# A change to a kernel

A Trainium2 kernel in Tile for eight cores. Each change is traced through the code before it is run; then its result is given, and at the end why.

## The inputs

From the reference program:

~~~python
D_MODEL = 2048
BATCH = 1
SEQ = 256
DEPTH = 1
CHUNK = 64
EPS = 1e-6
SSM_D_INNER = 2048
SSM_HEAD_DIM = 64
SSM_HEADS = SSM_D_INNER // SSM_HEAD_DIM
SSM_GROUPS = 4
SSM_HEADS_PER_GROUP = SSM_HEADS // SSM_GROUPS
SSM_STATE = 128
SSM_CONV = 4
SSD_CHUNK = 64
SSM_CONV_DIM = SSM_D_INNER + 2 * SSM_GROUPS * SSM_STATE
ATTN_HEADS = 16
ATTN_HEAD_DIM = 128
ATTN_D = ATTN_HEADS * ATTN_HEAD_DIM
IDX_HEADS = 16
IDX_HEAD_DIM = 64
TOPK_MAX = 256
ATTN_SCALE = ATTN_HEAD_DIM ** -0.5
IDX_SCALE = (IDX_HEAD_DIM ** -0.5) * (IDX_HEADS ** -0.5)
N_BRANCHES = 2
IN_SPLITS = (
    SSM_D_INNER,
    SSM_CONV_DIM,
    SSM_HEADS,
    ATTN_D,
    ATTN_D,
    ATTN_D,
    ATTN_D,
    IDX_HEADS * IDX_HEAD_DIM,
    IDX_HEAD_DIM,
    IDX_HEADS,
    N_BRANCHES * D_MODEL,
)
D_IN = sum(IN_SPLITS)
BRANCH_IN = SSM_D_INNER + ATTN_D
kernel_name = "hybrid_ssd_dsa_gated_block"
_drawn_inputs = setup_float32
def setup_float32(seed: int = 0) -> dict:
    key = jax.random.key(0)
    ks = jax.random.split(key, 14)
    f32 = jnp.float32
    x = jax.random.normal(ks[0], (BATCH, SEQ, D_MODEL), f32)
    w_in = jax.random.normal(ks[1], (DEPTH, D_MODEL, D_IN), f32) * D_MODEL ** -0.5
    conv_w = jax.random.normal(ks[2], (DEPTH, SSM_CONV, SSM_CONV_DIM), f32) * SSM_CONV ** -0.5
    conv_b = jax.random.normal(ks[3], (DEPTH, SSM_CONV_DIM), f32) * 0.02
    dt0 = jnp.exp(jax.random.uniform(ks[4], (DEPTH, SSM_HEADS), f32, np.log(1e-3), np.log(1e-1)))
    dt_bias = dt0 + jnp.log(-jnp.expm1(-dt0))
    a_log = jnp.log(jax.random.uniform(ks[5], (DEPTH, SSM_HEADS), f32, 1.0, 16.0))
    d_skip = 1.0 + 0.1 * jax.random.normal(ks[6], (DEPTH, SSM_HEADS), f32)
    gn_m = 1.0 + 0.02 * jax.random.normal(ks[7], (DEPTH, SSM_D_INNER), f32)
    gate_bias = 0.02 * jax.random.normal(ks[8], (DEPTH, N_BRANCHES * D_MODEL), f32)
    w_branch = jax.random.normal(ks[9], (DEPTH, BRANCH_IN, D_MODEL), f32) * (BRANCH_IN // N_BRANCHES) ** -0.5
    w_out = jax.random.normal(ks[10], (DEPTH, D_MODEL, D_MODEL), f32) * D_MODEL ** -0.5
    norm_in = 1.0 + 0.02 * jax.random.normal(ks[11], (DEPTH, D_MODEL), f32)
    norm_final = 1.0 + 0.02 * jax.random.normal(ks[12], (D_MODEL,), f32)
    return {"x": x, "w_in": w_in, "conv_w": conv_w, "conv_b": conv_b, "dt_bias": dt_bias,
            "a_log": a_log, "d_skip": d_skip, "gn_m": gn_m, "gate_bias": gate_bias,
            "w_branch": w_branch, "w_out": w_out, "norm_in": norm_in, "norm_final": norm_final}
def setup_float32(seed=0):
    import zlib
    import numpy as np
    out = dict(_drawn_inputs(seed))
    spreads = {}
    factors = {'conv_b': 13.696,
     'gn_m': 85.09,
     'gate_bias': 8.0,
     'norm_in': 3.484,
     'norm_final': 24.634,
     'd_skip': 49.142}
    for name, (base, spread) in spreads.items():
        noise = np.random.default_rng([zlib.crc32(name.encode()), seed]).standard_normal(out[name].shape)
        drawn = base * np.exp(spread * noise) if base else spread * noise
        out[name] = __import__('jax').numpy.asarray(drawn.astype(out[name].dtype))
    for name, factor in factors.items():
        out[name] = (out[name] * factor).astype(out[name].dtype)
    return out
def setup_inputs():
    return {k: jnp.asarray(v).astype(jnp.bfloat16) for k, v in setup_float32(0).items()}
~~~

## The kernel

This version passes the check below. Lines that stand in the diff are not repeated here, as marked.

~~~python
from contextlib import ExitStack
import numpy as np
import ml_dtypes
from concourse import mybir, bass
BF = mybir.dt.bfloat16
F32 = mybir.dt.float32
ALU = mybir.AluOpType
ACT = mybir.ActivationFunctionType
AX = mybir.AxisListType
GROUPS = [list(range(8))]
NEG = -1e30
ATTN_SCALE = 128 ** -0.5
SHARD = ("core_a", "core_b", "hbm")
C_Z, C_X, C_B, C_C, C_DT = 0, 2048, 4096, 4608, 5120
C_Q, C_K, C_V, C_GA = 5152, 7200, 9248, 11296
C_QI, C_KI, C_GM, C_GB = 13344, 14368, 14448, 16496
def input_shard_spec():
    return {
        "w_branch": (None, None, SHARD),
        "w_out": (None, None, SHARD),
        "gn_m": (None, SHARD),
        "dt_bias": (None, SHARD),
        "a_log": (None, SHARD),
        "d_skip": (None, SHARD),
        "norm_final": (SHARD,),
    }
# ... lines 27 to 33 stand in the diff
    parts["delta"] = np.zeros((128, 24))
    parts["delta"][np.arange(96), np.arange(96) % 24] = 1
    selh = np.zeros((128, 4, 128))
    for h in range(4):
        for base in (0, 4, 8):
            selh[base + h, h, :] = 1
    parts["selh"] = selh.reshape(128, 512)
    er = np.zeros((128, 4, 4, 24))
    for i in range(4):
        hh, g = divmod(i, 2)
        for r in range(4):
            er[2 * (4 * g + r) + hh, i, r, :] = 1
    parts["er"] = er.reshape(128, 384)
    offs, o = {}, 0
    for k, v in parts.items():
        offs[k] = (o, v.shape[1])
        o += v.shape[1]
    return np.concatenate(list(parts.values()), axis=1).astype(ml_dtypes.bfloat16), offs
def _visible():
    rows = []
    for r in range(8):
        for t in list(range(64 + 8 * r, 72 + 8 * r)) + list(range(128 + 16 * r, 144 + 16 * r)):
            rows.append(np.where(np.arange(256) < (t // 64 + 1) * 64, 0.0, NEG))
    return np.stack(rows).astype(ml_dtypes.bfloat16)
def kernel(tc, ins, outs):
    nc = tc.nc
    x, w_in = ins["x"], ins["w_in"]
    const_np, off = _constants()
    const_d = nc.inline_tensor(const_np, name="consts")
    vis_d = nc.inline_tensor(_visible(), name="vis")
    with ExitStack() as es:
        P = es.enter_context(tc.sbuf_pool(name="sb", bufs=1))
        W = es.enter_context(tc.sbuf_pool(name="wk", bufs=2))
        W8 = es.enter_context(tc.sbuf_pool(name="w8", bufs=10))
        PS = es.enter_context(tc.psum_pool(name="ps", bufs=6))
        PT = es.enter_context(tc.psum_pool(name="pt", bufs=2))
        def ps_tile(shape):
            return PS.tile([128, 512], F32, name="mm")[: shape[0], : shape[1]]
        def tpose(out_dtype):
            t = PT.tile([128, 512], F32, name="tp")[:]
            return t.bitcast(BF) if out_dtype == BF else t
        def w8():
            return W8.tile([128, 16, 256], BF, name="w8")
        qown = P.tile([128, 8, 24], BF, name="qown")
        bcA = P.tile([128, 8, 256], BF, name="bcA")
        bias0 = P.tile([128, 128], BF, name="bias0")
        bias1 = P.tile([128, 256], BF, name="bias1")
        ssall = P.tile([128, 8, 2], F32, name="ssall")
        ymA = P.tile([128, 8, 512], BF, name="ymA")
        yaA = P.tile([128, 8, 512], BF, name="yaA")
        mgA = [[P.tile([128, 8, 128], BF, name=f"mgA{t}{c}") for c in range(2)] for t in range(2)]
        finA = [P.tile([128, 8, 256], BF, name=f"finA{t}") for t in range(2)]
        ssE = [P.tile([128, 17], F32, name=f"ssE{t}") for t in range(2)]
        ssA = [s[:, 0:16].rearrange("p (r o) -> p r o", o=2) for s in ssE]
        t1 = P.tile([128, 2, 2, 128], F32, name="t1")
# ... lines 89 to 100 stand in the diff
            inc = sum(cc.remote_dma_broadcast_einops(dst, src, remote_sem=cc.sems[k], **pat) for dst, src in pairs)
            cc.wait_inc(cc.sems[k], inc, acquire=[dst for dst, _ in pairs])
        pw = PT.tile([128, 512], F32, name="tp")
        for _ in range(6):
            nc.tensor.matmul(pw[:], lhsT=wrm[:, 0:128], rhs=wrm, start=True, stop=True)
        x_sb = w8()[:].rearrange("p (t a) b -> p t (a b)", t=2)
        xv = x[0].rearrange("(t p) d -> p t d", p=128)
# ... lines 108 to 117 stand in the diff
            o, n = off[name]
            return cst[:rows, o:o + n]
        ident = C("ident")
        pid = nc.sync.partition_id()
        wv = w_in[0].rearrange("(k p) c -> p k c", p=128)
        queue = []
        def stream(out, in_):
            d = nc.sync.dma_start(out=out, in_=in_)
            if len(queue) >= 4:
                tc.add_manual_dep(d.ins, queue[-4].ins.name,
                                  mybir.DependencyInfo(mybir.DependencyClass.Sync, mybir.DependencyReason.DATA), reason="loads in flight")
            queue.append(d)
        def load_k(t, src, split):
            step = 16 // split
            for s in range(split):
                stream(t[:, s * step:(s + 1) * step, :], src[:, s * step:(s + 1) * step, :])
# ... lines 134 to 154 stand in the diff
        q.dma_start(out=rows1[0:96, :], in_=ins["conv_w"][0].rearrange("k (b p) -> (k b) p", p=128))
        q.dma_start(out=rows1[96:120, :], in_=ins["conv_b"][0].rearrange("(b p) -> b p", p=128))
        q.dma_start(out=rows2[0:32, :], in_=ins["gate_bias"][0].rearrange("(b p) -> b p", p=128))
        q.dma_start(out=rows2[32:34, :], in_=ins["gn_m"][0].rearrange("(k p) -> k p", p=128))
        hv = P.tile([128, 10], BF, name="hv")
        q.dma_start(out=hv[:, 0:4], in_=ins["dt_bias"][0].partition_broadcast(128))
        q.dma_start(out=hv[:, 4:8], in_=ins["a_log"][0].partition_broadcast(128))
        with nc.allow_non_contiguous_dma(reason="per-head scalars"):
            for h in range(2):
                q.dma_start(out=hv[64 * h:64 * h + 64, 8:10], in_=ins["d_skip"][0].rearrange("(j h) -> h j", h=2)[h].partition_broadcast(64))
# ... lines 165 to 184 stand in the diff
                    nc.tensor.transpose(ps[:, j * 256 + t * 128:j * 256 + (t + 1) * 128],
                                        x_sb[:, t, (4 * c + j) * 128:(4 * c + j + 1) * 128], ident)
            if c == 0:
                psg = tpose(BF)
# ... lines 189 to 215 stand in the diff
                for i in range(2):
                    nc.tensor.matmul(ps[:, t * 128:(t + 1) * 128], lhsT=parts[:, i, t:t + 1].to_broadcast([128, 128]), rhs=ident,
                                     start=i == 0, stop=i == 1)
            return ps
        def proj(w, c0, m, tok0=0, mid=None):
            ps = ps_tile([m, 256 - tok0])
            for k in range(16):
                if k == 8 and mid:
                    mid()
                nc.tensor.matmul(ps, lhsT=w[:, k, c0:c0 + m], rhs=xT[:, k, tok0:], start=k == 0, stop=k == 15)
            return ps
        def proj2(w, mids=()):
            ps = [ps_tile([128, 256]) for _ in range(2)]
            for kq in range(4):
                if kq in mids:
                    mids[kq]()
                for c in range(2):
                    for k in range(4 * kq, 4 * kq + 4):
                        nc.tensor.matmul(ps[c], lhsT=w[:, k, c * 128:(c + 1) * 128], rhs=xT[:, k, :], start=k == 0, stop=k == 15)
            return ps
        def normed_half(ps):
            half = W.tile([128, 256], F32, name="half")
            nc.vector.scalar_tensor_tensor(half[:], ps, 0.5, rb[:], ALU.mult, ALU.mult)
            return half
        def tanh(a):
            th = W.tile([128, 256], F32, name="th")
            nc.scalar.activation(th[:], a, ACT.Tanh)
# ... lines 243 to 276 stand in the diff
            nc.vector.tensor_tensor(u[:, i, 4:260], ps, rb[:], ALU.mult)
# ... lines 278 to 284 stand in the diff
            for i in range(2):
                tap(i, k)
        thx = [tanh(acc[i][:]) for i in range(2)]
        for i in range(2):
            silu_of(cv[i], thx[i], acc[i][:])
        hz, thz = [], []
# ... lines 291 to 296 stand in the diff
            return o
        psQ = proj2(wQ)
        zs = [P.tile([128, 256], F32, name=f"zs{j}") for j in range(2)]
        for j in range(2):
            silu_of(zs[j], thz[j], hz[j][:])
        qT = [qk_drain(psQ[j], ATTN_SCALE, f"qT{j}") for j in range(2)]
        nc.vector.tensor_copy(wM[:, :, 80:84], wM[:, :, bass.ds(pidv * 4 + 80, 4)])
        tri_f = P.tile([128, 128], F32, name="tri_f")
        nc.gpsimd.tensor_copy(tri_f[:], C("tri"))
        psq = proj(wQI, 0, 128, 64)
        qall = P.tile([128, 8, 24], BF, name="qall")
        nc.scalar.copy(qall[:, :, 0:8], psq[:, 0:64].rearrange("p (s f) -> p s f", f=8))
        nc.scalar.copy(qall[:, :, 8:24], psq[:, 64:192].rearrange("p (s f) -> p s f", f=16))
        gather(0, (qown[:], qall[:]), rearrange="R p S f -> S p R f")
        psM = ps_tile([128, 256])
        kw = P.tile([128, 2, 80], BF, name="kw")
        dtx = P.tile([128, 2, 4], F32, name="dtx")
        for t in range(2):
            pm = psM[:, t * 128:t * 128 + 84]
            for k in range(16):
                nc.tensor.matmul(pm, lhsT=xT[:, k, t * 128:(t + 1) * 128], rhs=wM[:, k, 0:84], start=k == 0, stop=k == 15)
        for t in range(2):
            nc.vector.tensor_scalar(kw[:, t, :], psM[:, t * 128:t * 128 + 80], rsd[:, t:t + 1], None, ALU.mult)
        for t in range(2):
            nc.vector.scalar_tensor_tensor(dtx[:, t, :], psM[:, t * 128 + 80:t * 128 + 84], rsd[:, t:t + 1], dtb, ALU.mult, ALU.add)
        dte = P.tile([128, 2, 4], F32, name="dte")
# ... lines 323 to 329 stand in the diff
            for t in range(2):
                nc.tensor.transpose(pkw[0:80, t * 128:(t + 1) * 128], kw[:, t, :], ident)
            nc.vector.tensor_copy(kT[0:64, :], pkw[0:64, 0:256])
            nc.scalar.copy(kT[64:128, :], pkw[0:64, 0:256])
            nc.scalar.copy(wown[:, 0:8], pkw[64:80, bass.ds(pida * 8 + 64, 8)])
            nc.scalar.copy(wown[:, 8:24], pkw[64:80, bass.ds(pida * 16 + 128, 16)])
        psB = proj(wBC, 0, 128, mid=keys)
        selw = P.tile([96, 4, 24], BF, name="selw")
        rel = P.tile([96, 4, 256], BF, name="rel")
        psw = tpose(F32)
        for i in range(4):
            nc.tensor.matmul(psw[0:96, i * 24:(i + 1) * 24], lhsT=C("er", 16)[:, i * 96:(i + 1) * 96], rhs=wown[:], start=True, stop=True)
        prel = []
        for hh in range(2):
            ps = ps_tile([96, 512])
            for g in range(2):
                nc.tensor.matmul(ps[:, g * 256:(g + 1) * 256], lhsT=qown[hh * 64:(hh + 1) * 64, 4 * g:4 * g + 4, :].rearrange("p r t -> p (r t)"),
                                 rhs=kT[hh * 64:(hh + 1) * 64, :], start=True, stop=True)
            prel.append(ps.rearrange("p (g s) -> p g s", g=2))
        conv_in(2, psB)
        nc.vector.tensor_tensor(selw[:], psw[0:96, 0:96].rearrange("p (i t) -> p i t", t=24),
                                C("delta", 96).unsqueeze(1).to_broadcast([96, 4, 24]), ALU.mult)
        for k in range(3):
            tap(2, k)
        for hh in range(2):
            nc.scalar.activation(rel[:, 2 * hh:2 * hh + 2, :], prel[hh], ACT.Relu)
        thb = tanh(acc[2][:])
        psK = [proj(wK, 0, 128)]
        psc = ps_tile([24, 256])
        for i in range(4):
            nc.tensor.matmul(psc, lhsT=selw[:, i, :], rhs=rel[:, i, :], start=i == 0, stop=i == 3)
# ... lines 361 to 366 stand in the diff
            m8 = W.tile([24, 8], F32, name="m8")
            nc.vector.max(m8[:], work[0][:])
            nxt = W.tile([24, 256], F32, name="work")
            nc.vector.match_replace(nxt[:], m8[:], work[0][:], -3e38)
            work[0] = nxt
        dt = P.tile([128, 2, 4], F32, name="dt")
        dta = P.tile([128, 2, 4], F32, name="dta")
        pac = tpose(F32)
        def acum():
            nc.tensor.matmul(pac[:, 0:4], lhsT=tri_f[:], rhs=dta[:, 0, :], start=True, stop=True)
            nc.tensor.matmul(pac[:, 4:8], lhsT=tri_f[:], rhs=dta[:, 1, :], start=True, stop=False)
            nc.tensor.matmul(pac[:, 4:8], lhsT=ones_f[:], rhs=dta[:, 0, :], start=False, stop=True)
        kkT = [qk_drain(psK[0], 1.0, "kT0")]
        top8()
        top8()
        nc.vector.scalar_tensor_tensor(dt[:], dtx[:], 0.0, dte[:], ALU.max, ALU.add)
        nc.vector.scalar_tensor_tensor(dta[:], dt[:], -1.0, aneg[:].unsqueeze(1).to_broadcast([128, 2, 4]), ALU.mult, ALU.mult)
        psK.append(proj(wK, 128, 128))
        vv = P.tile([128, 2, 256], BF, name="vv")
        def v_proj(t, mid):
            ps = ps_tile([128, 256])
            for k in range(16):
                if k == 8:
                    mid()
                nc.tensor.matmul(ps, lhsT=xT[:, k, t * 128:(t + 1) * 128], rhs=wVv[:, k, :], start=k == 0, stop=k == 15)
            return ps
        psV = [v_proj(0, acum)]
        top8()
        a3 = P.tile([128, 2, 3, 4], BF, name="a3")
        pacv = pac[:, 0:8].rearrange("p (t h) -> p t h", t=2)
        nac = P.tile([128, 2, 4], F32, name="nac")
        r1 = P.tile([128, 2, 4], F32, name="r1")
        nc.vector.tensor_copy(a3[:, :, 0, :], pacv)
        nc.vector.tensor_scalar(nac[:], pacv, -1.0, None, ALU.mult)
        nc.vector.tensor_tensor(r1[:], pacv, a3[:, :, 0, :], ALU.subtract)
        kkT.append(qk_drain(psK[1], 1.0, "kT1"))
        nc.vector.tensor_copy(a3[:, :, 1, :], r1[:])
# ... lines 404 to 416 stand in the diff
                    nc.tensor.transpose(pst[:, t * 256 + j * 128:t * 256 + (j + 1) * 128], cv[j][:, t * 128:(t + 1) * 128], ident)
            top8()
            nc.vector.tensor_tensor(xdt[:], pst[:, 0:512].rearrange("p (t h e) -> p t h e", t=2, e=64),
                                    dt[:].unsqueeze(3).to_broadcast([128, 2, 4, 64]), ALU.mult)
        nc.scalar.activation(vv[:, 0, :], psV[0], ACT.Identity, scale=rsd[:, 0:1])
        psV.append(v_proj(1, turn))
        top8()
        BC = P.tile([128, 2, 256], BF, name="BC")
        nc.scalar.copy(BC[:], bcA[:, bass.ds((pida // 2) * 2, 2), :])
        nc.scalar.activation(vv[:, 1, :], psV[1], ACT.Identity, scale=rsd[:, 1:2])
        pcb = ps_tile([128, 384])
        nc.tensor.matmul(pcb[:, 0:256], lhsT=BC[:, 0, 0:128], rhs=BC[:, 1, :], start=True, stop=True)
        nc.tensor.matmul(pcb[:, 256:384], lhsT=BC[:, 0, 128:256], rhs=BC[:, 1, 128:256], start=True, stop=True)
        cbs = P.tile([128, 384], F32, name="cbs")
# ... lines 431 to 437 stand in the diff
            nc.tensor.matmul(pd[:, 256:384], lhsT=ident, rhs=C("negm"), start=False, stop=True)
            dec = P.tile([128, 384], F32, name=f"dec{h}")
            nc.scalar.activation(dec[:, 0:256], pd[:, 0:256], ACT.Exp, bias=nac[:, 0, h:h + 1])
            nc.scalar.activation(dec[:, 256:384], pd[:, 256:384], ACT.Exp, bias=nac[:, 1, h:h + 1])
            return dec
        MT = []
        def weigh(dec, eng):
            m = P.tile([128, 384], BF, name=f"MT{len(MT)}")
            eng.tensor_tensor(m[:], dec[:], cbs[:], ALU.mult)
# ... lines 447 to 453 stand in the diff
        gather(2, (bias0[64:128, :], mb[0:8, 0:128]), (bias1[:], mb[8:24, :]), repeat="R p f -> S (R p) f")
        yz, sq = [], []
        def ssd_out(j):
            py = ps_tile([128, 256])
            for hh in range(2):
                h = 2 * j + hh
                o = py[hh * 64:(hh + 1) * 64, :]
                nc.tensor.matmul(o, lhsT=xdt[:, 0, h, :], rhs=MT[h][:, 0:256], start=True, stop=False)
                nc.tensor.matmul(o[:, 128:256], lhsT=xdt[:, 1, h, :], rhs=MT[h][:, 256:384], start=False, stop=True)
            y = P.tile([128, 256], F32, name=f"yz{j}")
            nc.vector.scalar_tensor_tensor(y[:], cv[j][:], dcol[:, j:j + 1], py, ALU.mult, ALU.add)
            nc.vector.tensor_tensor(y[:], y[:], zs[j][:], ALU.mult)
            yz.append(y)
            s = P.tile([128, 256], BF, name=f"sq{j}")
            nc.scalar.activation(s[:], y[:], ACT.Square)
            sq.append(s)
        wo = load_k(w8(), ins["w_out"][0].rearrange("(k p) c -> p k c", p=128), 4)
        xres = P.tile([128, 2, 256], BF, name="xres")
        stream(xres[:], xv[:, :, bass.ds(pid * 256, 256)])
        nf_bc = P.tile([128, 256], BF, name="nf_bc")
        stream(nf_bc[:], ins["norm_final"][:].partition_broadcast(128))
        sg = [P.tile([128, 256], F32, name=f"sg{h}") for h in range(2)]
# ... lines 476 to 484 stand in the diff
        def logits(h):
            pl, p, sm = [], [], []
            for t in range(2):
                n = 128 * (t + 1)
                pl.append(ps_tile([128, n]))
                nc.tensor.matmul(pl[t], lhsT=qT[h][:, t * 128:(t + 1) * 128], rhs=kkT[h][:, 0:n], start=True, stop=True)
            for t in range(2):
                n = 128 * (t + 1)
                nl = W.tile([128, 256], F32, name=f"nl{t}")
                nm = W.tile([128, 1], F32, name=f"nm{t}")
                nc.vector.tensor_tensor_reduce(nl[:, 0:n], pl[t], (bias0 if t == 0 else bias1)[:], -1.0, 3e38, ALU.add, ALU.min, nm[:])
                p.append(nl)
                sm.append(W.tile([128, 1], F32, name=f"sm{t}"))
                nc.scalar.activation(p[t][:, 0:n], nl[:, 0:n], ACT.Exp, bias=nm[:], scale=-1.0, accum_out=sm[t][:])
            return p, sm
        def softmax(p, sm):
            pn = []
            for t in range(2):
                n = 128 * (t + 1)
                rs = W.tile([128, 1], F32, name=f"rs{t}")
                nc.vector.reciprocal(rs[:], sm[t][:])
                pn.append(W.tile([128, 256], BF, name=f"pn{t}"))
                nc.vector.tensor_scalar(pn[t][:, 0:n], p[t][:, 0:n], rs[:], None, ALU.mult)
            return pn
        def transposed(pn):
            ptp = tpose(BF)
            for t in range(2):
                for s in range(t + 1):
                    c0 = 256 if s else t * 128
                    nc.tensor.transpose(ptp[:, c0:c0 + 128], pn[t][:, s * 128:(s + 1) * 128], ident)
            pT = W.tile([128, 384], BF, name="pT")
            nc.vector.tensor_copy(pT[:], ptp[:, 0:384])
            return pT
        def values(h, pT):
            po = ps_tile([128, 256])
            nc.tensor.matmul(po, lhsT=vv[:, 0, h * 128:(h + 1) * 128], rhs=pT[:, 0:256], start=True, stop=False)
            nc.tensor.matmul(po[:, 128:256], lhsT=vv[:, 1, h * 128:(h + 1) * 128], rhs=pT[:, 256:384], start=False, stop=True)
            nc.vector.tensor_tensor(ya[:, h * 256:(h + 1) * 256], po, sg[h][:], ALU.mult)
        tg = [P.tile([128, 2, 2, 128], F32, name=f"tg{b}") for b in range(2)]
# ... lines 524 to 537 stand in the diff
        l1 = logits(1)
        pn0 = softmax(*l0)
        psG = proj(wG[0], 128, 128)
        pT0 = transposed(pn0)
# ... lines 542 to 552 stand in the diff
            for j in range(2):
                nc.vector.scalar_tensor_tensor(ym[:, j * 256:(j + 1) * 256], yz[j][:], gn[:, j:j + 1], pg, ALU.mult, ALU.mult)
            gather(4, (ymA[:], ym[:]))
            values(0, pT0)
        psG = proj(wG[1], 0, 128, mid=norm_m)
        pT1 = transposed(pn1)
        gate_drain(1, 0, psG)
        psG = proj(wG[1], 128, 128, mid=lambda: values(1, pT1))
        gather(5, (yaA[:], ya[:]))
        gate_drain(1, 1, psG)
        pm = ps_tile([128, 512]).rearrange("p (t c n) -> p t c n", t=2, c=2)
        for c in range(2):
            for k in range(16):
                nc.tensor.matmul(pm[:, :, c, :], lhsT=wbr[0][:, k, c * 128:(c + 1) * 128],
                                 rhs=ymA[:, k // 2, (k % 2) * 256:(k % 2 + 1) * 256], start=k == 0, stop=k == 15)
        nc.vector.scalar_tensor_tensor(t1[:], tg[0][:], 1.0, pm, ALU.add, ALU.mult)
        for t in range(2):
            for c in range(2):
                pc = ps_tile([128, 128])
                for k in range(16):
                    o = (k % 2) * 256 + t * 128
                    nc.tensor.matmul(pc, lhsT=wbr[1][:, k, c * 128:(c + 1) * 128], rhs=yaA[:, k // 2, o:o + 128], start=k == 0, stop=k == 15)
                t2 = W.tile([128, 128], F32, name="t2")
                nc.vector.scalar_tensor_tensor(t2[:], tg[1][:, t, c], 1.0, pc, ALU.add, ALU.mult)
                mg = P.tile([128, 128], BF, name=f"mg{t}{c}")
                nc.vector.tensor_tensor(mg[:], t1[:, t, c], t2[:], ALU.add)
                gather(6 + 2 * t + c, (mgA[t][c][:], mg[:]))
        for t in range(2):
            po = [ps_tile([128, 128]) for _ in range(2)]
            for h in range(2):
                for r in range(8):
                    nc.tensor.matmul(po[h], lhsT=mgA[t][0][:, r, :], rhs=wo[:, 2 * r, h * 128:(h + 1) * 128], start=r == 0, stop=False)
            v = W.tile([128, 256], F32, name="half")
            sq2 = W.tile([128, 256], F32, name="th")
            ssf = P.tile([128, 2], F32, name=f"ssf{t}")
            for h in range(2):
                hs = slice(h * 128, (h + 1) * 128)
# ... lines 590 to 602 stand in the diff
            rf = W.tile([128, 1], F32, name="rf")
            rsqrt(rf[:], tot[:])
# ... lines 605 to 610 stand in the diff
~~~

## The check

Each version is built for the chip and then run in the instruction-level simulator with its race detector on. The run must end, and the outputs must be finite and agree with the reference within bounds. A version can fail by a data race, a semaphore race, a deadlock, NaN or inf, wrong values, a read of memory that it has not written, or a refusal by the build. The simulator fills memory that was never written with NaN and refuses most reads of bytes that still belong to an earlier tile. Tile gives a tile its slot at its first write; tiles of one tag take their slots in the order in which the code first writes them, while other ready work may be reordered; a deadlock over slots is found when the kernel is built.

## Change 1, to the kernel above

~~~diff
--- before.py
+++ after.py
@@ -27,7 +27,7 @@
 def _constants():
     parts = {}
     parts["ident"] = np.eye(128)
-    parts["ones"] = np.ones((128, 1))
+    parts["r512"] = np.full((128, 1), 1 / 512)
     s, t = np.arange(128)[:, None], np.arange(128)[None, :]
     parts["tri"] = np.where(t < s, 0.0, 1.0)
     parts["negm"] = np.where(t < s, NEG, 0.0)
@@ -89,12 +89,12 @@
         wrm = t1[:].rearrange("p a b c -> p (a b c)").bitcast(BF)[:, 0:512]
         nc.vector.memset(wrm, 0.0)
         for s in ssE:
-            nc.vector.memset(s[:, 16:17], 2048e-6)
+            nc.vector.memset(s[:, 16:17], 1e-6)
         nc.vector.memset(bias0[0:64, 0:64], 0.0)
         nc.vector.memset(bias0[0:64, 64:128], NEG)
         wM = P.tile([128, 16, 112], BF, name="wM")
         shared = [wM, qown, bcA, bias0, bias1, ssall, ymA, yaA, *mgA[0], *mgA[1], *finA, *ssE]
-        cc = es.enter_context(tc.collective(replica_groups=GROUPS, shared_outs=[s[:] for s in shared], sems=15))
+        cc = es.enter_context(tc.collective(replica_groups=GROUPS, shared_outs=[s[:] for s in shared], sems=17))
         es.enter_context(tc.manual_schedule())
         def gather(k, *pairs, **pat):
             pat = pat or {"repeat": "R p f -> S p R f"}
@@ -108,10 +108,11 @@
         cst = P.tile([128, const_np.shape[1]], BF, name="cst")
         nc.scalar.dma_start(out=cst[:, 0:128], in_=const_d[:, 0:128])
         rowsA = P.tile([16, 128], BF, name="rowsA")
-        for c in range(4):
-            nc.sync.dma_start(out=x_sb[:, :, c * 512:(c + 1) * 512], in_=xv[:, :, c * 512:(c + 1) * 512])
-            if c == 0:
-                nc.sync.dma_start(out=rowsA[:], in_=ins["norm_in"][0].rearrange("(k p) -> k p", p=128))
+        nc.scalar.dma_start(out=rowsA[:], in_=ins["norm_in"][0].rearrange("(k p) -> k p", p=128))
+        def x_piece(c):
+            return x_sb[:, :, c * 512:(c + 1) * 512], xv[:, :, c * 512:(c + 1) * 512]
+        for c in range(2):
+            nc.sync.dma_start(out=x_piece(c)[0], in_=x_piece(c)[1])
         warm = P.tile([128, 1], F32, name="warm")
         nc.scalar.activation(warm[:], t1[:, 0, 0, 0:1], ACT.Tanh)
         def C(name, rows=128):
@@ -134,21 +135,19 @@
             return t
         def load_w(o):
             return load_k(w8(), wv[:, :, bass.ds(o, 256)], 4)
-        wX = load_w(pid * 256 + C_X)
+        wX = w8()
+        for s in range(4):
+            ks = slice(4 * s, 4 * s + 4)
+            stream(wX[:, ks, :], wv[:, ks, bass.ds(pid * 256 + C_X, 256)])
+            if s < 2:
+                stream(*x_piece(s + 2))
+        wZ = load_w(pid * 256 + C_Z)
+        wQ = load_w(pid * 256 + C_Q)
         wMl = P.tile([128, 2, 112], BF, name="wMl")
         stream(wMl[:, :, 0:80], wv[:, bass.ds(pid * 2, 2), C_KI:C_KI + 80])
         stream(wMl[:, :, 80:112], wv[:, bass.ds(pid * 2, 2), C_DT:C_DT + 32])
-        wZ = load_w(pid * 256 + C_Z)
-        wQ = load_w(pid * 256 + C_Q)
         wQI = load_k(P.tile([128, 16, 128], BF, name="wQI"), wv[:, :, bass.ds(pid * 128 + C_QI, 128)], 4)
         wBC = load_k(P.tile([128, 16, 128], BF, name="wBC"), wv[:, :, bass.ds((pid % 2) * 512 + (pid // 2) * 128 + C_B, 128)], 4)
-        low = off["selh"][0]
-        stream(cst[:, 128:low], const_d[:, 128:low])
-        stream(cst[0:16, low:], const_d[0:16, low:])
-        wK = load_w(pid * 256 + C_K)
-        wVv = load_w(pid * 256 + C_V)
-        wGA = load_w(pid * 256 + C_GA)
-        wG = [load_w(pid * 256 + C_GM)]
         q = nc.gpsimd
         rows1 = P.tile([120, 128], BF, name="rows1")
         rows2 = P.tile([34, 128], BF, name="rows2")
@@ -165,20 +164,33 @@
         pidp = nc.gpsimd.partition_id()
         vis = P.tile([24, 256], BF, name="vis_sb")
         q.dma_start(out=vis[:], in_=vis_d[bass.ds(pidp * 24, 24), :])
+        q.memset(cst[:, off["selh"][0]:off["er"][0]], 0.0)
         ones_f = P.tile([128, 128], F32, name="ones_f")
         q.memset(ones_f[:], 1.0)
         mhalf = P.tile([128, 2], F32, name="mhalf")
         q.memset(mhalf[:], -0.5)
         u = P.tile([128, 3, 260], F32, name="u")
         q.memset(u[:, :, 0:4], 0.0)
+        asp = P.tile([128, 256], BF, name="asp")
+        q.memset(asp[:], 0.0)
         def rsqrt(out, total):
             nc.gpsimd.tensor_tensor(out, total, mhalf[:, :total.shape[1]], ALU.pow)
+        low = off["selh"][0]
+        stream(cst[:, 128:low], const_d[:, 128:low])
+        stream(cst[0:16, low:], const_d[0:16, low:])
+        wK = load_w(pid * 256 + C_K)
+        wVv = load_w(pid * 256 + C_V)
+        wGA = load_w(pid * 256 + C_GA)
+        wG = [load_w(pid * 256 + C_GM)]
+        wG.append(load_w(pid * 256 + C_GB))
+        wbv = ins["w_branch"][0].rearrange("(k p) c -> p k c", p=128)
+        wbr = [load_k(w8(), wbv[:, b * 16:(b + 1) * 16, :], 4) for b in range(2)]
         gT = P.tile([128, 16], F32, name="gT")
         xT = P.tile([128, 16, 256], BF, name="xT")
         ssx = P.tile([128, 2, 2], F32, name="ssx")
         rss = P.tile([128, 2], F32, name="rss")
         junk = w8()[:].rearrange("p a b -> p (a b)")[:, 0:1024]
-        for c in range(4):
+        def turn_x(c):
             ps = ps_tile([128, 512]).bitcast(BF)
             for j in range(4):
                 for t in range(2):
@@ -189,27 +201,18 @@
                 nc.tensor.transpose(psg[:, 0:16], rowsA[:], ident[0:16, 0:16])
                 nc.vector.tensor_copy(gT[:], psg[:, 0:16])
             for j in (0, 2):
-                if c == 3 and j == 2:
-                    for t in range(2):
-                        nc.scalar.activation(junk, x_sb[:, t, 1024:2048], ACT.Square, accum_out=ssx[:, t, 1:2])
-                    nc.vector.scalar_tensor_tensor(rss[:], ssx[:, :, 0], 2048e-6, ssx[:, :, 1], ALU.add, ALU.add)
-                    rsqrt(rss[:], rss[:])
                 k = 4 * c + j
                 nc.vector.tensor_tensor(xT[:, k:k + 2, :], ps[:, j * 256:j * 256 + 512].rearrange("p (k t) -> p k t", t=256),
                                         gT[:, k:k + 2].unsqueeze(2).to_broadcast([128, 2, 256]), ALU.mult)
-            if c == 1:
+            if c % 2:
+                h = c // 2
                 for t in range(2):
-                    nc.scalar.activation(junk, x_sb[:, t, 0:1024], ACT.Square, accum_out=ssx[:, t, 0:1])
-        wG.append(load_w(pid * 256 + C_GB))
-        wbv = ins["w_branch"][0].rearrange("(k p) c -> p k c", p=128)
-        wbr = [load_k(w8(), wbv[:, b * 16:(b + 1) * 16, :], 4) for b in range(2)]
-        def split2(cols, n, factor):
-            full = P.tile([128, 2], F32, name=f"{n}_f")
-            nc.vector.tensor_scalar(full[:], cols, factor, None, ALU.mult)
+                    nc.scalar.activation(junk, x_sb[:, t, h * 1024:(h + 1) * 1024], ACT.Square, scale=2048 ** -0.5, accum_out=ssx[:, t, h:h + 1])
+        def split2(cols, n):
             parts = P.tile([128, 2, 2], BF, name=f"{n}_s")
-            nc.vector.tensor_copy(parts[:, 0, :], full[:])
-            nc.vector.tensor_tensor(parts[:, 1, :], full[:], parts[:, 0, :], ALU.subtract)
-            return full, parts
+            nc.vector.tensor_copy(parts[:, 0, :], cols)
+            nc.vector.tensor_tensor(parts[:, 1, :], cols, parts[:, 0, :], ALU.subtract)
+            return parts
         def spread(parts):
             ps = ps_tile([128, 256])
             for t in range(2):
@@ -243,34 +246,36 @@
             return th
         def silu_of(o, th, half):
             nc.vector.scalar_tensor_tensor(o[:], th[:], 1.0, half, ALU.add, ALU.mult)
-        ps1 = tpose(BF)
-        nc.tensor.transpose(ps1[:, 0:120], rows1[:], ident[0:120, 0:120])
+        psX = proj2(wX, mids={0: lambda: (turn_x(0), turn_x(1)), 1: lambda: turn_x(2), 2: lambda: turn_x(3)})
+        nc.vector.scalar_tensor_tensor(rss[:], ssx[:, :, 0], 1e-6, ssx[:, :, 1], ALU.add, ALU.add)
+        rsqrt(rss[:], rss[:])
+        rsd = rss
+        cw = P.tile([128, 4, 3], F32, name="cw")
+        cbias = P.tile([128, 3], F32, name="cbias")
+        rb = P.tile([128, 256], F32, name="rb")
+        gbias = P.tile([128, 2, 2], F32, name="gbias")
+        gn = P.tile([128, 2], F32, name="gn")
+        hvf = P.tile([128, 10], F32, name="hvf")
         pidv = nc.vector.partition_id()
-        cw = P.tile([128, 4, 3], F32, name="cw")
-        cwv = ps1[:, 0:96].rearrange("p (k b) -> p k b", b=24)
-        nc.vector.tensor_scalar(cw[:, :, 0:2], cwv[:, :, bass.ds(pidv * 2, 2)], 0.5, None, ALU.mult)
-        bcb = (pidv % 2) * 4 + pidv // 2 + 16
-        nc.vector.tensor_scalar(cw[:, :, 2:3], cwv[:, :, bass.ds(bcb, 1)], 0.5, None, ALU.mult)
-        cbias = P.tile([128, 3], F32, name="cbias")
-        nc.vector.tensor_scalar(cbias[:, 0:2], ps1[:, bass.ds(pidv * 2 + 96, 2)], 0.5, None, ALU.mult)
-        nc.vector.tensor_scalar(cbias[:, 2:3], ps1[:, bass.ds(bcb + 96, 1)], 0.5, None, ALU.mult)
-        gather(14, (wM[:].rearrange("p (r k) c -> p r (k c)", k=2), wMl[:].rearrange("p k c -> p (k c)")))
-        psX = proj2(wX)
-        rsd, rparts = split2(rss[:], "rsd", 2048 ** 0.5)
-        ps = spread(rparts)
-        rb = P.tile([128, 256], F32, name="rb")
-        nc.vector.tensor_copy(rb[:], ps)
-        ps2 = tpose(BF)
-        nc.tensor.transpose(ps2[:, 0:34], rows2[:], ident[0:34, 0:34])
-        gbias = P.tile([128, 2, 2], F32, name="gbias")
-        nc.vector.tensor_scalar(gbias[:], ps2[:, 0:32].rearrange("p (b c) -> p b c", c=16)[:, :, bass.ds(pidv * 2, 2)], 0.5, None, ALU.mult)
-        gn = P.tile([128, 2], F32, name="gn")
-        nc.vector.tensor_copy(gn[:], ps2[:, 32:34])
-        hvf = P.tile([128, 10], F32, name="hvf")
-        nc.vector.tensor_copy(hvf[:], hv[:])
+        def params():
+            ps1 = tpose(BF)
+            nc.tensor.transpose(ps1[:, 0:120], rows1[:], ident[0:120, 0:120])
+            cwv = ps1[:, 0:96].rearrange("p (k b) -> p k b", b=24)
+            nc.vector.tensor_scalar(cw[:, :, 0:2], cwv[:, :, bass.ds(pidv * 2, 2)], 0.5, None, ALU.mult)
+            bcb = (pidv % 2) * 4 + pidv // 2 + 16
+            nc.vector.tensor_scalar(cw[:, :, 2:3], cwv[:, :, bass.ds(bcb, 1)], 0.5, None, ALU.mult)
+            nc.vector.tensor_scalar(cbias[:, 0:2], ps1[:, bass.ds(pidv * 2 + 96, 2)], 0.5, None, ALU.mult)
+            nc.vector.tensor_scalar(cbias[:, 2:3], ps1[:, bass.ds(bcb + 96, 1)], 0.5, None, ALU.mult)
+        rparts = split2(rss[:], "rsd")
+        def rows():
+            ps = spread(rparts)
+            nc.vector.tensor_copy(rb[:], ps)
+            ps2 = tpose(BF)
+            nc.tensor.transpose(ps2[:, 0:34], rows2[:], ident[0:34, 0:34])
+            nc.vector.tensor_scalar(gbias[:], ps2[:, 0:32].rearrange("p (b c) -> p b c", c=16)[:, :, bass.ds(pidv * 2, 2)], 0.5, None, ALU.mult)
+            nc.vector.tensor_copy(gn[:], ps2[:, 32:34])
+            nc.vector.tensor_copy(hvf[:], hv[:])
         dtb, dcol = hvf[:, 0:4], hvf[:, 8:10]
-        aneg = P.tile([128, 4], F32, name="aneg")
-        nc.scalar.activation(aneg[:], hvf[:, 4:8], ACT.Exp)
         acc = [P.tile([128, 256], F32, name=f"acc{i}") for i in range(3)]
         cv = [P.tile([128, 256], BF, name=f"cv{i}") for i in range(3)]
         def conv_in(i, ps):
@@ -278,7 +283,10 @@
             nc.scalar.activation(acc[i][:], u[:, i, 4:260], ACT.Identity, scale=cw[:, 3, i:i + 1], bias=cbias[:, i:i + 1])
         def tap(i, k):
             nc.vector.scalar_tensor_tensor(acc[i][:], u[:, i, 1 + k:257 + k], cw[:, k, i:i + 1], acc[i][:], ALU.mult, ALU.add)
-        psZ = proj2(wZ)
+        psZ = proj2(wZ, mids={1: params, 2: rows})
+        aneg = P.tile([128, 4], F32, name="aneg")
+        nc.scalar.activation(aneg[:], hvf[:, 4:8], ACT.Exp)
+        gather(14, (wM[:].rearrange("p (r k) c -> p r (k c)", k=2), wMl[:].rearrange("p k c -> p (k c)")))
         conv_in(0, psX[0])
         conv_in(1, psX[1])
         for k in range(3):
@@ -291,6 +299,7 @@
         for j in range(2):
             hz.append(normed_half(psZ[j]))
             thz.append(tanh(hz[j][:]))
+        pida = nc.scalar.partition_id()
         def qk_drain(ps, sc, name):
             o = P.tile([128, 256], BF, name=name)
             nc.vector.scalar_tensor_tensor(o[:], ps, sc, rb[:], ALU.mult, ALU.mult)
@@ -323,7 +332,6 @@
         nc.scalar.activation(dte[:], dtx[:], ACT.Abs)
         nc.scalar.activation(dte[:], dte[:], ACT.Exp, scale=-1.0)
         kT = P.tile([128, 256], BF, name="kTi")
-        pida = nc.scalar.partition_id()
         wown = P.tile([16, 24], BF, name="wown")
         def keys():
             pkw = tpose(BF)
@@ -361,6 +369,7 @@
         silu_of(cv[2], thb, acc[2][:])
         gather(1, (bcA[:], cv[2][:]))
         nc.scalar.activation(dte[:], dte[:], ACT.Ln, bias=1.0)
+        nc.scalar.activation(warm[:], warm[:], ACT.Exp)
         work = [W.tile([24, 256], F32, name="work")]
         nc.vector.tensor_tensor(work[0][:], psc, vis[:], ALU.add)
         def top8():
@@ -404,13 +413,12 @@
         top8()
         nc.vector.tensor_tensor(a3[:, :, 2, :], r1[:], a3[:, :, 1, :], ALU.subtract)
         top8()
-        asp = P.tile([12, 256], BF, name="asp")
         xdt = P.tile([128, 2, 4, 64], BF, name="xdt")
         def turn():
             pas = tpose(BF)
             for t in range(2):
                 nc.tensor.transpose(pas[0:12, t * 128:(t + 1) * 128], a3[:, t].rearrange("p a h -> p (a h)"), ident)
-            nc.vector.tensor_copy(asp[:], pas[0:12, 0:256])
+            nc.vector.tensor_copy(asp[0:12, :], pas[0:12, 0:256])
             pst = tpose(BF)
             for t in range(2):
                 for j in range(2):
@@ -431,7 +439,7 @@
         nc.scalar.copy(cbs[:], pcb)
         def decay(h):
             pd = ps_tile([128, 384])
-            sel = C("selh", 12)[:, h * 128:(h + 1) * 128]
+            sel = C("selh")[:, h * 128:(h + 1) * 128]
             nc.tensor.matmul(pd[:, 0:256], lhsT=sel, rhs=asp[:], start=True, stop=False)
             nc.tensor.matmul(pd[:, 0:128], lhsT=ident, rhs=C("negm"), start=False, stop=True)
             nc.tensor.matmul(pd[:, 256:384], lhsT=sel, rhs=asp[:, 128:256], start=True, stop=False)
@@ -447,7 +455,7 @@
             MT.append(m)
         dec4 = [decay(h) for h in range(4)]
         for h in range(4):
-            weigh(dec4[h], nc.gpsimd if h > 1 else nc.vector)
+            weigh(dec4[h], nc.vector if h % 2 else nc.gpsimd)
         top8()
         mb = P.tile([24, 256], BF, name="mb")
         nc.vector.tensor_scalar(mb[:], work[0][:], -2e38, NEG, ALU.is_gt, ALU.mult)
@@ -476,9 +484,9 @@
         psGA = proj(wGA, 0, 128)
         hg = normed_half(psGA)
         thg = tanh(hg[:])
-        psGA = proj(wGA, 128, 128, mid=lambda: ssd_out(0))
+        ssd_out(0)
+        psGA = proj(wGA, 128, 128, mid=lambda: ssd_out(1))
         silu_of(sg[0], thg, hg[:])
-        ssd_out(1)
         hg = normed_half(psGA)
         thg = tanh(hg[:])
         ya = P.tile([128, 512], BF, name="ya")
@@ -524,14 +532,14 @@
         def gate_drain(b, c, ps):
             half = normed_half(ps)
             nc.scalar.activation(tg[b][:, :, c, :], half[:].rearrange("p (t n) -> p t n", t=2), ACT.Tanh, bias=gbias[:, b, c:c + 1])
-        psG = proj(wG[0], 0, 128)
         pss = tpose(F32)
         for t in range(2):
             for j in range(2):
-                nc.tensor.matmul(pss[:, t:t + 1], lhsT=sq[j][:, t * 128:(t + 1) * 128], rhs=C("ones"), start=j == 0, stop=j == 1)
+                nc.tensor.matmul(pss[:, t:t + 1], lhsT=sq[j][:, t * 128:(t + 1) * 128], rhs=C("r512"), start=j == 0, stop=j == 1)
         ssc = P.tile([128, 2], F32, name="ssc")
         nc.vector.tensor_copy(ssc[:], pss[:, 0:2])
         gather(3, (ssall[:], ssc[:]))
+        psG = proj(wG[0], 0, 128)
         silu_of(sg[1], thg, hg[:])
         l0 = logits(0)
         gate_drain(0, 0, psG)
@@ -542,11 +550,11 @@
         pn1 = softmax(*l1)
         gss = P.tile([128, 2], F32, name="gss")
         g0 = (pidv // 2) * 2
-        nc.vector.scalar_tensor_tensor(gss[:], ssall[:, bass.ds(g0, 1), :].rearrange("p o f -> p (o f)"), 512e-6,
+        nc.vector.scalar_tensor_tensor(gss[:], ssall[:, bass.ds(g0, 1), :].rearrange("p o f -> p (o f)"), 1e-6,
                                        ssall[:, bass.ds(g0 + 1, 1), :].rearrange("p o f -> p (o f)"), ALU.add, ALU.add)
         rsqrt(gss[:], gss[:])
         gate_drain(0, 1, psG)
-        _, gparts = split2(gss[:], "grs", 512 ** 0.5)
+        gparts = split2(gss[:], "grs")
         ym = P.tile([128, 512], BF, name="ym")
         def norm_m():
             pg = spread(gparts)
@@ -590,13 +598,14 @@
                 for r in range(8):
                     nc.tensor.matmul(po[h], lhsT=mgA[t][1][:, r, :], rhs=wo[:, 2 * r + 1, hs], start=False, stop=r == 7)
                 nc.vector.scalar_tensor_tensor(v[:, hs], po[h], 0.5, xres[:, t, hs], ALU.mult, ALU.add)
-                nc.scalar.activation(sq2[:, hs], v[:, hs], ACT.Square, accum_out=ssf[:, h:h + 1])
+                nc.scalar.activation(sq2[:, hs], v[:, hs], ACT.Square, scale=2048 ** -0.5, accum_out=ssf[:, h:h + 1])
                 fin = P.tile([128, 128], BF, name=f"fin{t}{h}")
                 nc.vector.tensor_tensor(fin[:], v[:, hs], nf_bc[:, hs], ALU.mult)
                 if h == 0:
                     gather(10 + 2 * t, (finA[t][:, :, hs], fin[:]))
                 else:
-                    gather(11 + 2 * t, (ssA[t], ssf[:]), (finA[t][:, :, hs], fin[:]))
+                    gather(15 + t, (ssA[t], ssf[:]))
+                    gather(11 + 2 * t, (finA[t][:, :, hs], fin[:]))
         for t in range(2):
             tot = W.tile([128, 1], F32, name="tot")
             nc.vector.tensor_reduce(tot[:], ssE[t][:], AX.X, ALU.add)
@@ -605,6 +614,8 @@
             ob = w8()[:, 0:8, :]
             for i in range(4):
                 rs = slice(2 * i, 2 * i + 2)
-                nc.vector.tensor_scalar(ob[:, rs, :], finA[t][:, rs, :], rf[:], 2048 ** 0.5, ALU.mult, ALU.mult)
-                eng = nc.scalar if i % 2 else nc.sync
-                eng.dma_start(out=outs[0][0, t * 128:(t + 1) * 128, i * 512:(i + 1) * 512], in_=ob[:, rs, :].rearrange("p r c -> p (r c)"))
+                if t == 0 or i % 2:
+                    nc.scalar.activation(ob[:, rs, :], finA[t][:, rs, :], ACT.Copy, scale=rf[:])
+                else:
+                    nc.vector.tensor_scalar(ob[:, rs, :], finA[t][:, rs, :], rf[:], None, ALU.mult)
+                nc.sync.dma_start(out=outs[0][0, t * 128:(t + 1) * 128, i * 512:(i + 1) * 512], in_=ob[:, rs, :].rearrange("p r c -> p (r c)"))
~~~

### Trace

1. The diff, hunk by hunk.
 - Constants: column `ones` becomes `r512`, still one column wide.
 - The eps column of `ssE` goes from 2048e-6 to 1e-6. Collective semaphores go from 15 to 17.
 - `rowsA` moves to the scalar queue. Only `x_piece(0)` and `x_piece(1)` load up front, and pieces 2 and 3 are streamed between the `wX` pieces.
 - `wZ` and `wQ` come before `wMl`. The constants and `wK`, `wVv`, `wGA`, `wG[0]` move below the gpsimd setup, and `wG[1]`, `wbr[0]`, `wbr[1]` join them there, above `junk = w8()` (tag `w8`, bufs=10).
 - `asp` becomes [128,256] and is zeroed; `cst` selh columns are zeroed.
 - The turn loop becomes `turn_x(c)`, called from `proj2(wX, mids=...)`. The squares gain a scale, and `split2` loses its factor.
 - Parameter work moves into `params` and `rows`, run inside `proj2(wZ)`. `gather(14)` moves after it.
 - `pida` moves up. A warm Exp is added. `decay` uses 128 rows. The `weigh` engines and the `ssd_out` and `pss` positions change.
 - The final gathers split onto k = 15 and 16. The output drain uses ACT Copy, with the stores on sync.

2. Constants. `r512` is 1/512, a power of two and exact in bf16. `pss` then holds sum/512 per core, and two cores of 256 channels each add to the group mean over 512. `gss` adds 1e-6. Before, the sum plus 512e-6 was raised to -0.5 and multiplied by 512**0.5, which is the same value. Closed by `rhs=C("r512")` and the 1e-6 in `gss`.

3. Final norm. `scale=2048 ** -0.5` inside Square gives v²/2048. `ssE` has 16 such columns plus 1e-6, so `rf` needs no factor. For `rss`, two halves plus 1e-6 give the mean, and `rsd = rss`. Consistent.

4. Semaphores. The new indices are 15 and 16 with `sems=17`. The others run 0..14 (6 + 2t + c gives 6..9, 10 + 2t gives 10 and 12, 11 + 2t gives 11 and 13), all distinct.

5. `asp` and `cst`. Does `decay` read unwritten rows? `q.memset(asp[:], 0.0)` covers rows 12..127, and `asp[0:12, :]` is copied in `turn`. The memset of `cst` covers the selh columns on all rows, and the later stream writes rows 0:16 of them. `selh` is nonzero only at rows base + h ≤ 11, so zeros meet zeros. The `er` columns are read only at 16 rows. Closed.

6. The `w8` slots, ten of them. First writes in code order after the change:
 - 1 `x_sb` (the `x_piece(0)` DMA)
 - 2 `wX`
 - 3 `wZ`
 - 4 `wQ`
 - 5 `wK`
 - 6 `wVv`
 - 7 `wGA`
 - 8 `wG[0]`
 - 9 `wG[1]`
 - 10 `wbr[0]`
 - 11 `wbr[1]`
 - 12 `junk`, written by `nc.scalar.activation(junk, ..., ACT.Square, ...)` inside `turn_x(1)`

 `wQI` and `wBC` come from `P` and do not count. In the old order `junk` was 9th and `wG[1]` 10th, so both had free slots; `wbr[0]`, the 11th, came after the whole turn loop had read `x_sb`. Now `wbr[1]` is the first tile without a free slot, and `junk` is the second. Two tiles must be released before the first Square can run.

7. Which tiles can be released before `junk` is written?
 - `x_sb`: its readers include the Squares `x_sb[:, t, h * 1024:(h + 1) * 1024]`, whose output is `junk`. It is not released before `junk` has a slot.
 - `wX`: its last reader is the last matmul of `proj2(wX)`. That needs `turn_x(0..3)` transposes on PE and the `xT` drains, which are `nc.vector.tensor_tensor`. None of these waits for ACT, so at run time `wX` could be released. That is one slot.
 - `wZ`: `proj2(wZ, mids={1: params, 2: rows})` puts `spread(rparts)` before its matmuls for kq = 2 and 3. `rparts` comes from `rss`, `rss` from `ssx`, and `ssx` is the `accum_out` of the Squares. `wZ` therefore waits for `junk`.
 - `wQ`, `wK`, `wVv`, `wGA`, `wG`, `wbr[0]` are read by PE after `proj2(wZ)`, so they wait as well.

8. Could `junk` take the single slot that `wX` leaves? Tiles of one tag are first written in code order, and the `stream` calls of `wbr[1]` precede the first call of `turn_x`. `wbr[1]` takes that slot. `junk` then needs a second one, and step 7 shows that every other holder waits directly or through PE order for the Square that writes `junk`. The cycle is: Square needs a slot for `junk`; the slot needs the release of `x_sb` or `wZ`; `x_sb` needs that same Square, and `wZ` needs `ssx` from it. If slots rotate strictly, `wbr[1]` waits for `x_sb` and the circle is shorter still. Under `tc.manual_schedule()` taken in written order, `wbr[1]` asks for a slot before any reader of `x_sb` has been placed, again with no way out.

9. Could an unseen `w8()` or a larger pool alter the count? `bufs=10` is printed, and an additional `w8()` would only worsen it. The printed hunks cover the setup from `wX` to `junk`.

10. PSUM during `proj2(wX)`. The `mm` tag has six slots: four `turn_x` tiles and two `psX` tiles, so no cycle. `tp` has two: `pw`, then `psg`, which is drained at once by vector. `ps1` and `ps2` follow, each drained on vector.

11. Later items. `ssd_out(0)` now stands between projections, and its `py` is drained by vector. `pss` reads `sq` after both `ssd_out` calls. The `ACT.Copy` with `scale=rf[:]` is a per-partition pointer scale, which the Trainium skill's "ScalarE: Activation LUTs" page describes as a normal operand. `weigh` on gpsimd reads `dec` and `cbs`, both in SBUF. `gather(14)` still comes before `wM` is first read by the `tensor_copy` after `psQ`. `pida` is defined before its uses. No fault in these.

12. Weighing. The arithmetic, indices and operands hold. The slot cycle of steps 6 to 8 does not depend on timing: eleven large tiles are first written ahead of `junk`, ten slots exist, and only `wX` can be freed without `junk`. It is met while the slots are assigned, before any run. The forecast is a deadlock over the `w8` slots, found at build.

Verdict before the run: it deadlocks (chance of passing: 4 in 100).

### Result

The version deadlocked.

~~~text
concourse.bass_interp.DeadlockException: Deadlock detected!
Tile w8_249 (needed by I-277, InstActivation from kernel.py::210) is waiting for a slot of tag 'w8' (without tag= or offset=, a tile's tag is its name) of pool 'w8' (bufs=10); all of that tag's slots are held by w8_143, w8_161, w8_166, w8_210, w8_215, w8_220, w8_225, w8_230, w8_235, w8_240.
If the tiles on a line above must be live at the same time, raise bufs= for their tag or give some of them another tag.
Core 0, ins I-278, InstActivation from kernel.py::210 deadlocked waiting for instruction I-277, InstActivation from kernel.py::210 to complete in instruction I-278
Core 0, ins I-317, InstActivation from kernel.py::210 deadlocked waiting for instruction I-278, InstActivation from kernel.py::210 to complete in instruction I-317
Core 0, ins I-335, InstTensorScalarPtr from kernel.py::250 deadlocked waiting for instruction I-278, InstActivation from kernel.py::210 to complete in instruction I-335
Core 0, ins I-335, InstTensorScalarPtr from kernel.py::250 deadlocked waiting for instruction I-317, InstActivation from kernel.py::210 to complete in instruction I-335
Core 0, ins I-336, InstTensorTensor from kernel.py::177 deadlocked waiting for instruction I-335, InstTensorScalarPtr from kernel.py::250 to complete in instruction I-336
Core 0, ins I-344, InstTensorLoad from kernel.py::259 deadlocked waiting for instruction I-335, InstTensorScalarPtr from kernel.py::250 to start in instruction I-344
Core 0, ins I-346, InstTensorCopy from kernels/kernel
~~~

## Trying a fix

Steps 6 to 8 found it. Tile w8_249 is `junk`, needed by the Square I-277. Eleven tiles now precede it at `bufs=10`; the ten listed holders are what remains after `wX` alone frees a slot. I-335 waits for Squares I-278 and I-317, keeping `wZ` held.

~~~diff
--- before.py
+++ after.py
@@ -184,6 +184,4 @@
         wG = [load_w(pid * 256 + C_GM)]
         wG.append(load_w(pid * 256 + C_GB))
-        wbv = ins["w_branch"][0].rearrange("(k p) c -> p k c", p=128)
-        wbr = [load_k(w8(), wbv[:, b * 16:(b + 1) * 16, :], 4) for b in range(2)]
         gT = P.tile([128, 16], F32, name="gT")
         xT = P.tile([128, 16, 256], BF, name="xT")
@@ -248,4 +246,6 @@
             nc.vector.scalar_tensor_tensor(o[:], th[:], 1.0, half, ALU.add, ALU.mult)
         psX = proj2(wX, mids={0: lambda: (turn_x(0), turn_x(1)), 1: lambda: turn_x(2), 2: lambda: turn_x(3)})
+        wbv = ins["w_branch"][0].rearrange("(k p) c -> p k c", p=128)
+        wbr = [load_k(w8(), wbv[:, b * 16:(b + 1) * 16, :], 4) for b in range(2)]
         nc.vector.scalar_tensor_tensor(rss[:], ssx[:, :, 0], 1e-6, ssx[:, :, 1], ALU.add, ALU.add)
         rsqrt(rss[:], rss[:])
~~~

Nine `w8` tiles, `x_sb` through `wG[1]`, now precede `junk`, which takes the tenth slot. `wbr[0]` and `wbr[1]` follow all four `turn_x` calls and can take slots from `x_sb`, `wX` or `junk`, none of which waits for them. No memory is added. The remaining risk is a second fault hidden by the build deadlock, for instance in the split final gathers, the per-partition scale of `ACT.Copy`, or a left-out line. Chance of passing: 84 in 100.

The patched version passed the check.

The pass confirms that the two `wbr` loads moved below `proj2(wX, ...)` end the slot cycle; the patched version was not run on a chip. The patch cures the fault. `wbr[0]`, tenth in the change, is the eleventh tile again, as in the kernel above, so its load must wait for a slot to be released. It gives up the early place of those loads, while `wG[1]` keeps the one the change gave it. A separate tile for `junk` would leave all three in their early places in the code, with `wbr[1]` still waiting for a slot, at a cost in SBUF; no run tried it. No run tested the change's other hunks alone.

## Why change 1 failed

A tile takes its slot at its first write, and tiles of one tag are first written in code order; both rules come from the check's description. The old order protected these lines: `junk` was ninth of ten, and `wbr[0]`, the eleventh, came after all reads of `x_sb`. Moving the line `junk = w8()` up would not advance its slot, since its first write stays in the Square.

On a chip. The build stops while the instructions are being ordered, so no program exists and nothing reaches a chip.

The trace in hindsight. Steps 6 and 7 and the first account in step 8 decided it, and their counts hold.

Step 8 is false in its last alternative: "`wbr[1]` asks for a slot before any reader of `x_sb` has been placed, again with no way out". The message has ten holders and stops at the Square that writes `junk`, so ten of the eleven earlier tiles still held slots, one had been released, and `wbr[1]` had got a slot, likely that of `wX`. Its other alternative, "If slots rotate strictly", did not happen either.

The pass of the patched version closes the doubts about constants, semaphores, `asp` and `cst` for the simulator.

To carry over. When the first writes of a tag change their order, list them in code order against `bufs`, and check for each tile past the free slots that enough earlier tiles can be released without the write that waits for the slot.
